# A change to a kernel

A Trainium2 kernel in raw Bass. Each change is traced through the code before it is run; then its result is given, and at the end why.

## The inputs

From the reference program:

~~~python
D_MODEL = 1024
BATCH = 1
SEQ = 1024
DEPTH = 2
N_MIXERS = 2
N_GDN_LAYERS = (DEPTH + N_MIXERS - 1) // N_MIXERS
N_GLA_LAYERS = DEPTH // N_MIXERS
CHUNK = 64
CONV_K = 4
GDN_HEADS = 8
GDN_DK = 128
GDN_DV = 256
GDN_KEY = GDN_HEADS * GDN_DK
GDN_VAL = GDN_HEADS * GDN_DV
GDN_QKV = 2 * GDN_KEY + GDN_VAL
GDN_IN = GDN_QKV + GDN_VAL + 2 * GDN_HEADS
GLA_HEADS = 4
GLA_DK = 128
GLA_DV = 256
GLA_KEY = GLA_HEADS * GLA_DK
GLA_VAL = GLA_HEADS * GLA_DV
GLA_RANK = 16
GLA_GATE_NORM = 16.0
GLA_IN = 2 * GLA_KEY + 2 * GLA_VAL + GLA_RANK
DEEP_ALPHA = (2.0 * DEPTH) ** 0.25
DEEP_BETA = (8.0 * DEPTH) ** -0.25
LN_EPS = 1e-5
RMS_EPS = 1e-6
L2_EPS = 1e-6
DEPTH_2 = 1
N_META = 16
BLOCK = 128
PAD = BLOCK - N_META
WINDOW = 128
A_HEADS = 8
A_KV_HEADS = 2
A_HEAD_DIM = 64
B_HEADS = 8
B_HEAD_DIM = 64
B_Q_RANK = 256
B_KV_RANK = 128
IDX_HEADS = 4
IDX_DIM = 64
TOPK_MAX = 256
N_BUCKETS = 32
MAX_DISTANCE = 128
TOTAL_HEADS = A_HEADS + B_HEADS
EPS = 1e-6
NEG = -1e30
def setup_inputs(seed=0):
    out = dict(first_inputs(seed))
    for name, value in second_inputs(seed + 1).items():
        if name != "x":
            out[name + "_2"] = value
    return out
def setup_inputs(seed=0):
    import zlib
    import numpy as np
    out = dict(_drawn_inputs(seed))
    spreads = {}
    factors = {'gdn_norm_w': 8.0,
     'gla_b_gk': 4.798,
     'gla_norm_w': 8.0,
     'attn_norm_g_2': 3.48,
     'b_gates_2': 8.0,
     'q_norm_g_2': 8.0,
     'kv_norm_g_2': 7.266,
     'idx_k_ln_g_2': 6.475,
     'idx_k_ln_b_2': 8.0,
     'sinks_2': 64.0,
     'rel_bias_2': 2.988,
     'ffn_norm_g_2': 6.584}
    for name, (base, spread) in spreads.items():
        noise = np.random.default_rng([zlib.crc32(name.encode()), seed]).standard_normal(out[name].shape)
        drawn = base * np.exp(spread * noise) if base else spread * noise
        out[name] = jnp.asarray(drawn.astype(out[name].dtype))
    for name, factor in factors.items():
        out[name] = (out[name] * factor).astype(out[name].dtype)
    return out
~~~

## The kernel

This version passes the check below. Parts that the changes do not touch are left out, as marked.

~~~python
import math
from contextlib import ExitStack
import numpy as np
import concourse.bass as bass
from concourse import mybir
F32 = mybir.dt.float32
I32 = mybir.dt.int32
ALU = mybir.AluOpType
ACT = mybir.ActivationFunctionType
AX = mybir.AxisListType
T = 1024
D = 1024
# ... lines 13 to 22 left out
NSLOT = 4
# ... lines 24 to 37 left out
class Queue:
    def __init__(self, sem):
        self.sem, self.ops, self.n, self.seen, self.pending = sem, [], 0, {}, []
    def do(self, fn, after=(), inc=True):
# ... lines 42 to 56 left out
        self.ops.append((waits, fn, inc))
        return (self.sem, self.n)
    def last(self):
        if not self.n:
            return None
        assert self.ops[-1][2]
        return (self.sem, self.n)
def program(nc, I, out, stop_after=None):
    ctx = ExitStack()
    with ctx:
# ... lines 67 to 69 left out
        def sem(name):
            s = ctx.enter_context(nc.semaphore(name))
            sem_names.append(s)
            return len(sem_names) - 1
        PE, AC, DV, PL, SP = (Queue(sem(f"s_{n}")) for n in ("pe", "act", "dve", "pool", "sp"))
        engines = [PE, AC, DV, PL]
        def mm(o, l, r, start, stop, after=(), inc=False):
            return PE.do(lambda e: e.matmul(o, l, r, start=start, stop=stop), after, inc)
        def tr(o, i, ident, after=(), inc=False):
            return PE.do(lambda e: e.transpose(o, i, ident), after, inc)
        def act(o, i, f, after=(), bias=0.0, scale=1.0, acc=None):
            if acc is None:
                return AC.do(lambda e: e.activation(o, i, f, bias=bias, scale=scale), after)
            return AC.do(lambda e: e.activation(o, i, f, bias=bias, scale=scale, accum_out=acc), after)
        def ts(o, i, s1, s2, o0, o1=None, after=(), q=None):
            if o1 is None:
                return (q or DV).do(lambda e: e.tensor_scalar(o, i, s1, None, o0), after)
            return (q or DV).do(lambda e: e.tensor_scalar(o, i, s1, s2, o0, o1), after)
        def stt(o, i0, s, i1, o0, o1, after=()):
            return DV.do(lambda e: e.scalar_tensor_tensor(o, i0, s, i1, o0, o1), after)
        def tt(o, i0, i1, op, after=(), q=None):
            return (q or DV).do(lambda e: e.tensor_tensor(o, i0, i1, op), after)
        def cp(o, i, after=()):
            return DV.do(lambda e: e.tensor_copy(o, i), after)
        def red(o, i, op, after=()):
            return DV.do(lambda e: e.tensor_reduce(o, i, AX.X, op), after)
        def recip(o, i, after=()):
            return DV.do(lambda e: e.reciprocal(o, i), after)
        def mset(o, v, after=(), q=None):
            return (q or PL).do(lambda e: e.memset(o, v), after)
        def asel(o, i, pattern, base, mult, op, fill, after=()):
            return PL.do(lambda e: e.affine_select(out=o, in_=i, compare_op=op, fill=fill, base=base,
                                                   pattern=pattern, channel_multiplier=mult), after)
        dma_sems = {}
        def dma(o, i, key, after=(), q=None):
            if key not in dma_sems:
                dma_sems[key] = [sem(f"d_{key}"), 0]
            s = dma_sems[key]
            prev = (s[0], s[1]) if s[1] else None
            s[1] += 16
# ... lines 110 to 115 stand in the diff
                q.pending.append(all_)
            return all_
        y = sb("y", [128, NT, D])
        slots = [sb(f"w{i}", [128, 4096]) for i in range(NSLOT)]
        xT = sb("xT", [128, 8, T])
        consts = sb("consts", [128, 5 * 128])
        ident, U, ones, U16 = (consts[:, i * 128:(i + 1) * 128] for i in range(4))
# ... lines 123 to 126 left out
        def take(n):
            a = top[0]
            top[0] += n
            assert top[0] <= AR, top[0]
            return arena[:, a:a + n]
# ... lines 132 to 134 left out
        class Banks:
            def __init__(self, ids, pair=False):
                self.ids, self.at, self.pair = ids, 0, pair
            def get(self):
                i = self.ids[self.at % len(self.ids)]
                self.at += 1
                both = [2 * i, 2 * i + 1] if self.pair else [i]
                w = []
                for b in both:
                    assert freed[b] != "held", b
                    w.append(freed[b])
                    freed[b] = "held"
                return (PP[i] if self.pair else bank[i]), w, both
        def give(both, t):
            for b in both:
                freed[b] = t
# ... lines 151 to 154 left out
        def load_next(slot, after):
            i = state["next"]
            if i >= len(plan):
                return
            state["next"] += 1
            n = plan[i][2]
            slab_slot[i] = slot
            slab_ticket[i] = dma(slots[slot][:, 0:n], I["wall"][i, :, 0:n], f"w{slot}", after)
        used = [0]
        def slab(name, idx):
            i = used[0]
            used[0] += 1
            assert plan[i][:2] == (name, idx), (plan[i], name, idx)
            s = slab_slot[i]
# ... lines 169 to 177 stand in the diff
            a = cursor[0]
# ... lines 179 to 185 stand in the diff
        tU = asel(U, U, [[1, 128]], 0, -1, ALU.is_ge, 0.0, t0)
        t0 = mset(U16, 1.0 / 16.0)
        tU16 = asel(U16, U16, [[1, 128]], 0, -1, ALU.is_ge, 0.0, t0)
        tones = mset(ones, 1.0)
        tcm = mset(cm05, -0.5)
        tmask = dma(masks[:, 0:7, :], I["masks"], "masks")
        tconst = [tid, tU, tU16, tones, tcm, tmask]
        def row(o, name, n):
            return dma(o, I[name].partition_broadcast(128), name)
        def col(o, name):
            return dma(o, I[name], name)
        def rsqrt(o, i, after=()):
            n = i.shape[-1]
            return tt(o, i, cm05[0:i.shape[0], 0:n], ALU.pow, [after, tcm], q=PL)
        def interleave(gens):
            live = list(gens)
            while live:
                for g in list(live):
                    for _ in range(g[1]):
                        try:
                            next(g[0])
                        except StopIteration:
                            live.remove(g)
                            break
# ... lines 210 to 216 stand in the diff
                tp = tr(b[:, t * 128:(t + 1) * 128], og[:, t * 128:(t + 1) * 128], ident, [w, t_og, tid], t == 3)
            yield
            t_oT = tt(oT.rearrange("p (j t c) -> p j t c", j=2, t=2), b.rearrange("p (j t c) -> p j t c", j=2, t=2),
                      nwc.unsqueeze(1).unsqueeze(3).to_broadcast([128, 2, 2, 128]), ALU.mult,
                      [tp, t_nw, st.get("oT_read")])
            give(h, t_oT)
            yield
            for hf in range(2):
                b, w, h = ring.get()
                for t in range(4):
                    tp = mm(b, oT[:, t * 128:(t + 1) * 128], wo[:, t * 1024 + hf * 512:t * 1024 + hf * 512 + 512],
# ... lines 228 to 230 left out
                if first:
                    st["y"][n] = stt(yv, yv, ALPHA, b, ALU.mult, ALU.add, [tp, st["y"][n]])
                else:
                    st["y"][n] = tt(yv, yv, b, ALU.add, [tp, st["y"][n]])
                give(h, st["y"][n])
            st["oT_read"] = tp
            fin.append(tp)
        def gate_tile(n, wg, t_wg, gs, ring, fin, gs_free):
            b, w, h = ring.get()
            for k in range(8):
                tp = mm(b, xT[:, k, n * 128:(n + 1) * 128], wg[:, k * 512:(k + 1) * 512], k == 0, k == 7,
                        [w, st["xT"][n], t_wg], k == 7)
                yield
            fin.append(tp)
            t_th = act(gs, b, ACT.Tanh, [tp, gs_free], scale=0.5)
            t_gs = stt(gs, gs, 1.0, b, ALU.add, ALU.mult, t_th)
            st[("gs", n)] = t_gs
            give(h, t_gs)
            st[("gate_mm", n)] = tp
        def gated_norm(o, t_o, rq, gs, t_gs, scr, scr_free, tiny, key):
# ... lines 251 to 257 left out
            if rq is not None:
                t = tt(f, r, rq, ALU.mult, t)
            else:
                f = r
            for j in range(2):
                c = slice(j * 256, (j + 1) * 256)
                t2 = stt(gs[:, c], o[:, c], f[:, j:j + 1], gs[:, c], ALU.mult, ALU.mult, [t, t_gs, t_o])
            st[key] = t2
            return t2, tss
        def layer_norm_tile(n, g_row, b_row, t_rows, tiny):
# ... lines 268 to 272 left out
            t = ts(r[:, 0:1], mv[:, 1:2], 1e-5, None, ALU.add, None, t)
            t = rsqrt(r[:, 1:2], r[:, 0:1], t)
            t = ts(v, v, mv[:, 0:1], r[:, 1:2], ALU.subtract, ALU.mult, [t, ta])
            st["ln_free"] = t
            t = tt(v, v, g_row, ALU.mult, [t, t_rows])
            st["y"][n] = tt(v, v, b_row, ALU.add, t)
        def to_xT(n, src, t_src, pairs, free, gcol=None):
            b, w, h = pairs.get()
            for k in range(8):
                tp = tr(b[:, k * 128:(k + 1) * 128], src[:, k * 128:(k + 1) * 128], ident, [w, t_src], k == 7)
            o = xT[:, :, n * 128:(n + 1) * 128]
            v = b.rearrange("p (k c) -> p k c", k=8)
            if gcol is None:
                st["xT"][n] = act(o, v, ACT.Copy, [tp, free])
            else:
                st["xT"][n] = tt(o, v, gcol.unsqueeze(2).to_broadcast([128, 8, 128]), ALU.mult, [tp, free])
            give(h, st["xT"][n])
# ... lines 290 to 305 stand in the diff
        nwg = sm(2)
        t_nwg = col(nwg, "gdn_nw")
        wba = Wba = sb("wba", [128, 128])
        t_wba = col(wba[:, :], "w_ba")
        alr, dtr = sm(8), sm(8)
        t_al = row(alr, "gdn_a_log", 8)
        t_dt = row(dtr, "gdn_dt_bias", 8)
        beta, gg, gc, eg, ekd, egl = (sm(64) for _ in range(6))
        tmp = sm(64)
        rqk = sm(32)
# ... lines 316 to 359 stand in the diff
            wv, t_wv, s_v = slab("gdn_v", g)
            pairs = Banks([0, 1], pair=True)
            spare = Banks([6])
            vpair = Banks([2], pair=True)
            acc_free = [group_end, group_end]
            sq_b, sq_w, sq_h = spare.get()
            t_qk = []
            t_v = None
            conv = [(wqk, t_wqk, i) for i in range(4)] + [(wv, t_wv, i) for i in range(4)]
            late = []
            def finish_v(i, a, acc, t_s):
                b, w, h = vpair.get()
                for n in range(8):
                    tp = tr(b[:, n * 128:(n + 1) * 128], acc[:, n * 128:(n + 1) * 128], ident, [w, t_s], n == 7)
                hd = 2 * g + i // 2
                t = tt(vtok[:, :, i * 128:(i + 1) * 128], b.rearrange("p (n c) -> p n c", n=8),
                       v3(beta)[:, :, hd:hd + 1].to_broadcast([128, 8, 128]), ALU.mult, [tp, t_beta, group_end])
                give(h, t)
                acc_free[a] = tp
                return t
            def finish_q(i, a, acc, t_s):
                t_sq = act(acc, qk[:, i, :], ACT.Square, [t_s])
                for n in range(8):
                    tp = mm(sq_b[:, i * 8 + n:i * 8 + n + 1], acc[:, n * 128:(n + 1) * 128], ones[:, 0:1], True, True,
                            [sq_w, t_sq], n == 7)
# ... lines 385 to 395 stand in the diff
                    drop(s_v, tp)
                a = i % 2
                acc = accs[a]
                f = g * 8 + i
                t = act(acc, b, ACT.Copy, [tp, acc_free[a], t_cw], scale=cw[:, f, 3:4])
                for s_ in range(1, 4):
                    t = stt(acc[:, s_:], b[:, 0:T - s_], cw[:, f, 3 - s_:4 - s_], acc[:, s_:], ALU.mult, ALU.add, [t, tp])
                give(h, t)
                if i < 4:
                    t_s = act(qk[:, i, :], acc, ACT.Silu, [t, group_end])
                    t_qk.append(t_s)
                    late.append(lambda i=i, a=a, acc=acc, t_s=t_s: t_qk.append(finish_q(i, a, acc, t_s)))
# ... lines 408 to 415 stand in the diff
            t = tt(rqk, rqk, cm05[:, 0:32], ALU.pow, [t, tcm, group_end], q=PL)
            t = ts(rqk[:, 0:16], rqk[:, 0:16], 128.0 ** -0.5, None, ALU.mult, None, t)
            rq = rqk[:, 0:16].rearrange("p (j n) -> p n j", j=2)
            rk = rqk[:, 16:32].rearrange("p (j n) -> p n j", j=2)
            t_r = t
            h0 = 2 * g
            def two(a):
                return v3(a)[:, :, h0:h0 + 2]
            def pj(a):
                return a.rearrange("p (n j) -> p n j", n=8)
            t = tt(pj(s_A), two(beta), rk, ALU.mult, [t_r, t_dec, group_end])
            t2 = tt(pj(s_kbe), pj(s_A), two(eg), ALU.mult, t)
            t3 = tt(pj(s_kd), two(ekd), rk, ALU.mult, t2)
            t4 = cp(pj(tmp16), rq, t3)
            t_sc = [t, t2, t3, t4, t_r]
# ... lines 431 to 438 stand in the diff
                cs = slice(n * 128, (n + 1) * 128)
                prev = rec.get(("T", n - 1))
                prev2 = rec.get(("R", n - 2))
                tu = [ts(rhsU[:, j * 128:(j + 1) * 128], U, v3(gg)[:, n, h0 + j:h0 + j + 1], None, ALU.mult, None,
                         [t_g, tU, prev], q=PL) for j in range(2)]
                b, w, h = tb.get()
                for j in range(2):
                    tp1 = tr(b[:, j * 128:(j + 1) * 128], qk[:, 2 + j, cs], ident, [w, t_all], j == 1)
                tp = mm(b[:, 256:512], ones, rhsU, True, True, tu, True)
# ... lines 448 to 451 left out
                for j in range(2):
                    c = slice(j * 128, (j + 1) * 128)
                    rr.append(ts(dt_[:, c], b[:, 256 + j * 128:384 + j * 128], v3(gc)[:, n, h0 + j:h0 + j + 1], 0.0,
                                 ALU.subtract, ALU.min, [tp, prev, t_dec]))
                for j in range(2):
                    c = slice(j * 128, (j + 1) * 128)
                    t_kbe.append(ts(kbe[:, c], b[:, c], pj(s_kbe)[:, n, j:j + 1], None, ALU.mult, None, [tp1, prev, t_all]))
                t = act(dt_, dt_, ACT.Exp, rr)
                for j in range(2):
                    c = slice(j * 128, (j + 1) * 128)
                    t_kd.append(act(kd[p][:, c], b[:, c], ACT.Copy, [tp1, prev2, t_all, rr, t_kbe],
                                    scale=pj(s_kd)[:, n, j:j + 1]))
                give(h, [t_kd, rr, t_kbe])
                t_D = asel(dt_.rearrange("p (j c) -> p j c", j=2), dt_.rearrange("p (j c) -> p j c", j=2),
                           [[0, 2], [1, 128]], 0, -1, ALU.is_ge, 0.0, t)
                b, w, h = tb.get()
                for j in range(2):
                    mm(b[:, j * 128:(j + 1) * 128], qk[:, 2 + j, cs], qk[:, 2 + j, cs], True, True, [w, t_all])
# ... lines 470 to 542 left out
            def recur(n, fin):
                p = n % 2
                cs = slice(n * 128, (n + 1) * 128)
                ready = rec[("T", n)]
# ... lines 547 to 571 left out
                if n < 7:
# ... lines 573 to 577 left out
                    if n:
                        t_s = [stt(S[:, j * 256:(j + 1) * 256], S[:, j * 256:(j + 1) * 256],
                                   v3(egl)[:, n, h0 + j:h0 + j + 1], b[:, j * 256:(j + 1) * 256], ALU.mult, ALU.add,
                                   [tp, t_S, rec["S_read"]]) for j in range(2)]
                    else:
                        t_s = [cp(S, b, [tp, group_end])]
                    give(h, t_s)
                    rec["S"] = t_s
                b, w, h = rb.get()
                for j in range(2):
                    e = slice(j * 256, (j + 1) * 256)
                    tp = mm(b[:, e], qkT[p][:, j * 128:(j + 1) * 128], vnew[:, e], True, True, [w, t_vn, ready], j == 1)
                rec["vnew_read"] = tp
                rec[("R", n)] = tp
                yield
                if n:
                    t_o = tt(ob, o1s, b, ALU.add, [tp, t_o1, st.get("ob_read")])
                else:
                    t_o = cp(ob, b, [tp, st.get("ob_read")])
                give(h, t_o)
                t_og, rec["o1_read"] = gated_norm(ob, t_o, pj(tmp16)[:, n, :], gs[p], st[("gs", n)], o1s, t_o,
                                                  (ss_, ms_, r_, f_), "gn_free")
                st["ob_read"] = t_og
                rec[("og", n)] = t_og
            rec["banks"] = Banks([6, 7])
            fin = []
            if g == 0:
                st["oT_read"] = None
            def gate(n):
                return gate_tile(n, wg, t_wg, gs[n % 2], fill_ring, fin, [rec.get(("og_read", n - 2)), group_end])
            def emit_out(n):
                yield from norm_out(n, gs[n % 2], rec[("og", n)], wo, t_wo, nwg, t_nwg, oT, fill_ring, g == 0, fin)
                rec[("og_read", n)] = fin[-1]
            def fill(n):
                if n >= 1:
# ... lines 613 to 623 stand in the diff
                if n == 6:
# ... lines 625 to 631 stand in the diff
        pr = Banks([0, 1, 2, 3], pair=True)
        for n in range(8):
            layer_norm_tile(n, gb[0], gb[1], t_rows, ln_tiny)
            to_xT(n, y[:, n, :], st["y"][n], pr, group_end)
        group_end = barrier()
        def finish(t_out):
            names = list(sem_names)
            block = ctx.enter_context(nc.Block())
            def play(q, e):
                for waits, fn, inc in q.ops:
                    for s, v in waits:
                        e.wait_ge(names[s], v)
                    i = fn(e)
# ... lines 645 to 647 left out
            def _(e):
# ... lines 649 to 652 left out
            def _(e):
                play(PE, e)
            @block.vector
            def _(e):
                play(DV, e)
            @block.scalar
            def _(e):
                play(AC, e)
            @block.gpsimd
            def _(e):
                play(PL, e)
        def dump():
            o3 = out.rearrange("(n p) d -> p n d", p=128)
            return [dma(o3, y[:, :, :], "out", [st["y"], barrier()])]
# ... lines 667 to 670 left out
        gk = take(2048).rearrange("p (n c) -> p n c", n=8)
        lowT = take(1024)
        qk = take(4096).rearrange("p (j t) -> p j t", j=4)
        vtok = take(4096).rearrange("p (n e) -> p n e", n=8)
        bb, kdf = take(256), take(256)
        Fs = [take(256), take(256)]
        qe, kd, AT, eb = ([take(256), take(256)] for _ in range(4))
        ob, S, oT = (take(512) for _ in range(3))
        gs = [take(512), take(512)]
        rows = take(512)
        mi = masks[:, :, :].bitcast(I32)
        t_mi = dma(mi, I["imasks"], "mi", group_end)
        wlow = wba[:, :]
        t_wlow = dma(wlow, I["w_low"], "w_ba", group_end)
        wup = rows[0:17, 0:512]
        t_wup = [dma(rows[0:16, 0:512], I["w_up"], "wup", group_end), dma(rows[16:17, 0:512], I["b_gk"], "bgk", group_end)]
        ss_, ms_, r_, f_ = (sm(2) for _ in range(4))
        nwg = sm(2)
        t_nwg = ts(nwg, nwg, 0.5, None, ALU.mult, None, dma(nwg, I["gla_nw"], "gla_nw", group_end))
        pr = Banks([0], pair=True)
        b, w, h = pr.get()
        t_one = mset(lowT[0:32, :], 1.0, group_end)
        for hf in range(2):
            for k in range(8):
                tp = mm(b[0:16, hf * 512:hf * 512 + 512], wlow[:, k * 16:(k + 1) * 16], xT[:, k, hf * 512:hf * 512 + 512],
                        k == 0, k == 7, [w, t_wlow, st["xT"]], hf == 1 and k == 7)
        t_low = act(lowT[0:16, :], b[0:16, :], ACT.Copy, [tp, t_one])
        give(h, t_low)
        t_z = [mset(AT[0], 0.0, group_end), mset(AT[1], 0.0, group_end)]
        gk_end = barrier()
        group_end = gk_end
        for g in range(2):
# ... lines 703 to 708 stand in the diff
                if i == 3:
# ... lines 710 to 738 stand in the diff
            tb = Banks([2, 3, 4, 5])
            rec = {"banks": Banks([6, 7])}
            h0 = 2 * g
            def t_phase(n):
                p = n % 2
                cs = slice(n * 128, (n + 1) * 128)
                prev = rec.get(("T", n - 1))
                prev2 = rec.get(("R", n - 2))
                b, w, h = tb.get()
                for j in range(2):
                    tp = mm(b[:, j * 128:(j + 1) * 128], gk[:, n, j * 128:(j + 1) * 128], U16, True, True,
                            [w, t_gk, tU16], j == 1)
# ... lines 751 to 754 left out
                t_eb = act(eb[p], bb, ACT.Exp, [t_b, prev2])
                t = [ts(kdf[:, j * 128:(j + 1) * 128], bb[:, j * 128:(j + 1) * 128], bb[:, j * 128 + 127:j * 128 + 128],
                        None, ALU.subtract, None, [t_b, prev]) for j in range(2)]
                t_ek = act(kdf, kdf, ACT.Exp, t, scale=-1.0)
                e3 = kdf.rearrange("p (j c) -> p j c", j=2)
                t_qe = tt(qe[p].rearrange("p (j c) -> p j c", j=2), qk[:, 0:2, cs],
                          eb[p].rearrange("p (j c) -> p j c", j=2), ALU.mult, [t_eb, t_qk, prev2])
                t_kf = tt(kdf.rearrange("p (j c) -> p j c", j=2), qk[:, 2:4, cs], e3, ALU.mult, [t_ek, t_qk, prev])
                yield
                b, w, h = tb.get()
                for j in range(2):
                    tp = tr(b[:, j * 128:(j + 1) * 128], kdf[:, j * 128:(j + 1) * 128], ident, [w, t_kf], j == 1)
# ... lines 767 to 769 left out
                b, w, h = tb.get()
                for j in range(2):
                    tp = mm(b[:, j * 128:(j + 1) * 128], qk[:, 2 + j, cs], qk[:, j, cs], True, True, [w, t_qk], j == 1)
                A3 = AT[p].rearrange("p (j c) -> p j c", j=2)
                def pick(l, b, h, tp, t_at):
                    m = mi[:, l, :].unsqueeze(1).to_broadcast([128, 2, 128])
                    d = b[:, 0:256].rearrange("p (j c) -> p j c", j=2)
                    t = DV.do(lambda e: e.copy_predicated(A3, m, d), [tp, t_at, t_mi, prev2, t_z])
                    give(h, t)
# ... lines 779 to 805 stand in the diff
                rec["F0"], rec["F1"] = t_F
                rec[("T", n)] = [t_at, t_kd, t_qe, t_kf, tp]
            def recur(n, fin):
                p = n % 2
                ready = rec[("T", n)]
                rb = rec["banks"]
                t_S = rec.get("S")
                b, w, h = rb.get()
                for j in range(2):
                    e = slice(j * 256, (j + 1) * 256)
                    c = slice(j * 128, (j + 1) * 128)
                    tp = mm(b[:, e], AT[p][:, c], vtok[:, n, e], True, n == 0, [w, ready, t_vs], n == 0 and j == 1)
                    if n:
                        tp = mm(b[:, e], qe[p][:, c], S[:, e], False, True, t_S, j == 1)
                yield
                t_o = cp(ob, b, [tp, st.get("ob_read"), group_end])
                t_og, t_scr = gated_norm(ob, t_o, None, gs[p], st[("gs", n)], b, t_o, (ss_, ms_, r_, f_), "gn_free")
                give(h, [t_og, t_scr])
                st["ob_read"] = [t_og, t_scr]
                rec[("og", n)] = t_og
                t_sr = tp
                if n < 7:
                    b, w, h = rb.get()
                    for j in range(2):
                        e = slice(j * 256, (j + 1) * 256)
                        tp = mm(b[:, e], kd[p][:, j * 128:(j + 1) * 128], vtok[:, n, e], True, True, [w, ready, t_vs], j == 1)
                    yield
                    if n:
                        t_s = [stt(S[:, j * 256:(j + 1) * 256], S[:, j * 256:(j + 1) * 256],
                                   eb[p][:, j * 128 + 127:j * 128 + 128], b[:, j * 256:(j + 1) * 256], ALU.mult, ALU.add,
                                   [tp, t_S, t_sr]) for j in range(2)]
                    else:
                        t_s = [cp(S, b, [tp, group_end])]
                    give(h, t_s)
                    rec["S"] = t_s
                    rec[("R", n)] = [tp, t_s, t_sr]
                else:
                    rec[("R", n)] = [tp]
            fin = []
            def gate(n):
                return gate_tile(n, wg, t_wg, gs[n % 2], fill_ring, fin, [rec.get(("og_read", n - 2)), group_end])
            def emit_out(n):
                yield from norm_out(n, gs[n % 2], rec[("og", n)], wo, t_wo, nwg, t_nwg, oT, fill_ring, g == 0, fin)
                rec[("og_read", n)] = fin[-1]
            def fill(n):
                if n >= 1:
# ... lines 852 to 860 stand in the diff
                if n == 6:
# ... lines 862 to 868 stand in the diff
        cursor[0] = 0
        ln_tiny = (sm(12), sm(2), sm(2))
        for n in range(8):
            layer_norm_tile(n, gb[0], gb[1], t_rows, ln_tiny)
        group_end = barrier()
# ... lines 874 to 880 left out
        ckvT, ikT, akT = take(NKEY), take(NKEY), take(NKEY)
        ckv = take(1152).rearrange("p (n c) -> p n c", n=9)
        av = take(1152).rearrange("p (n c) -> p n c", n=9)
        iqT = take(2048).rearrange("p (t c) -> p t c", t=2)
        aqT = take(4096).rearrange("p (t c) -> p t c", t=4)
        bqnT = take(2048).rearrange("p (t c) -> p t c", t=2)
        mT = take(128)
        free_at = top[0]
        hnb = [take(1024), take(1024)]
        bqn = take(256)
        ikn = [take(128), take(128)]
        vec = [take(384), take(384)]
        rows_b = take(512)
# ... lines 894 to 897 left out
        t_g = dma(gcol, I["attn_g"], "attn_g", group_end)
        t_qng = dma(qng, I["q_norm_g"], "qng", group_end)
        t_kvg = dma(kvg, I["kv_norm_g"].partition_broadcast(128), "kvg", group_end)
# ... lines 901 to 920 left out
        def rms_rows(src, dst, p, t_src, dst_free, tn, n_feat, eps=1e-6):
# ... lines 922 to 939 left out
        ring = Banks([0, 1])
# ... lines 941 to 979 left out
        pairs = Banks([2, 3], pair=True)
# ... lines 981 to 1054 left out
        group_end = barrier()
# ... lines 1056 to 1094 left out
        def swa(i):
            cs = slice(i * 128, (i + 1) * 128)
            k0, ln, bo = (16 + 128 * (i - 1), 256, 0) if i else (0, 144, 112)
            for j in range(4):
# ... lines 1099 to 1122 left out
                first = 128 if i else 16
# ... lines 1124 to 1147 left out
        def index(i):
# ... lines 1149 to 1157 left out
            t_w = []
# ... lines 1159 to 1183 left out
        def mla(i):
# ... lines 1185 to 1206 left out
            def scores(hd):
# ... lines 1208 to 1210 left out
                t_s = []
# ... lines 1212 to 1265 left out
            for hd in range(1, 8):
                gens = [scores(hd), values(hd - 1)]
# ... lines 1268 to 1276 left out
        for i in range(8):
            gens = [(mla(i), 1), (swa(i), 1)]
# ... lines 1279 to 1281 left out
        group_end = barrier()
# ... lines 1283 to 1291 left out
        t_g = dma(gcol, I["ffn_g"], "attn_g", group_end)
# ... lines 1293 to 1298 left out
        ring = Banks([0, 1, 2, 3])
# ... lines 1300 to 1362 left out
        group_end = barrier()
# ... lines 1364 to 1369 left out
        pairs = Banks([0, 1, 2, 3], pair=True)
        for t0_, nt in FF_HALVES:
            t_a = []
# ... lines 1373 to 1384 left out
            ring = Banks([0, 1, 2, 3])
            for n in range(8):
                for hf in range(2):
                    b, w, h = ring.get()
                    for t_ in range(nt):
                        wt, tw, _ = dn[t_ // 4]
# ... lines 1391 to 1444 left out
    for name, g, _ in slab_plan():
# ... lines 1446 to 1526 left out
~~~

## The check

Each version is built for the chip and then run in the instruction-level simulator with its race detector on. The run must end, and the outputs must be finite and agree with the reference within bounds. A version can fail by a data race, a semaphore race, a deadlock, NaN or inf, wrong values, a read of memory that it has not written, or a refusal by the build. The simulator fills memory that was never written with NaN and refuses most reads of bytes that still belong to an earlier tile.

## Change 1, to the kernel above

~~~diff
--- before.py
+++ after.py
@@ -110,6 +110,8 @@
             k = s[0]
             (q or SP).do(lambda e: e.dma_start(o, i).then_inc(sem_names[k], 16), [after, prev], inc=False)
             return (s[0], s[1])
+        def marks():
+            return [q.last() for q in engines]
         def barrier():
             all_ = [q.last() for q in engines]
             for q in engines + [SP]:
@@ -169,9 +171,8 @@
             return slots[s], slab_ticket[i], s
         def drop(s, t):
             load_next(s, t)
-        t_xT = dma(xT[:, :, :], I["xT"], "xT")
-        for i in range(NSLOT):
-            load_next(i, None)
+        t_x0 = dma(xT[:, :, 0:512], I["xT"][:, :, 0:512], "xT0")
+        load_next(0, None)
         small = sb("small", [128, 768])
         cursor = [0]
         def sm(n):
@@ -179,7 +180,6 @@
             cursor[0] += n
             assert cursor[0] <= 768, cursor[0]
             return small[:, a:a + n]
-        t_y = dma(y[:, :, :], I["x"].rearrange("(n p) d -> p n d", p=128), "y")
         t0 = mset(consts[:, 0:128], 0.0)
         tid = asel(ident, ident, [[-1, 128]], 0, 1, ALU.not_equal, 1.0, t0)
         t0 = mset(U, 1.0)
@@ -210,7 +210,7 @@
         def run(g):
             for _ in g:
                 pass
-        st = {"xT": [t_xT] * 8, "y": [t_y] * 8}
+        st = {}
         def norm_out(n, og, t_og, wo, t_wo, nwc, t_nw, oT, ring, first, fin):
             b, w, h = ring.get()
             for t in range(4):
@@ -290,16 +290,16 @@
             return tp
         qk = take(4096).rearrange("p (j t) -> p j t", j=4)
         vtok = take(4096).rearrange("p (n e) -> p n e", n=8)
-        shared = take(2048)
-        accs = [shared[:, 0:1024], shared[:, 1024:2048]]
-        Am = shared[:, 0:1792].rearrange("p (l c) -> p l c", l=7)
-        kbe = shared[:, 1792:2048]
-        rhsU, dt_, BT, A, Wb = (take(256) for _ in range(5))
+        Am = take(1792).rearrange("p (l c) -> p l c", l=7)
+        kbe, rhsU, dt_, BT, A, Wb = (take(256) for _ in range(6))
         kd = [take(256) for _ in range(2)]
         qkT = [take(256) for _ in range(2)]
         nwT = [take(256) for _ in range(2)]
         XX = [take(512) for _ in range(2)]
-        vnew, o1s, ob, S, oT = (take(512) for _ in range(5))
+        shared = take(2048)
+        accs = [shared[:, 0:1024], shared[:, 1024:2048]]
+        vnew, o1s, ob, oT = (shared[:, i * 512:(i + 1) * 512] for i in range(4))
+        S = take(512)
         gs = [take(512) for _ in range(2)]
         cw = sm(128).rearrange("p (t k) -> p t k", t=32)
         t_cw = col(cw, "conv_w")
@@ -316,44 +316,57 @@
         s_kbe, s_kd, s_A, tmp16 = (sm(16) for _ in range(4))
         ss_, ms_, r_, f_ = (sm(2) for _ in range(4))
         ln_tiny = (sm(12), sm(2), sm(2))
+        t_x1 = dma(xT[:, :, 512:1024], I["xT"][:, :, 512:1024], "xT1")
+        st["xT"] = [t_x0] * 4 + [t_x1] * 4
+        for i in range(1, NSLOT):
+            load_next(i, None)
+        st["y"] = [dma(y[:, :, :], I["x"].rearrange("(n p) d -> p n d", p=128), "y")] * 8
         t = ts(nwg, nwg, 0.5, None, ALU.mult, None, t_nwg)
         t_nwg = t
         def v3(a, k=8):
             return a.rearrange("p (n h) -> p n h", n=8)
-        b0 = Banks([6, 7])
-        b, w, h = b0.get()
-        for n in range(8):
-            for k in range(8):
-                tp = mm(b[:, n * 16:(n + 1) * 16], xT[:, k, n * 128:(n + 1) * 128], wba[:, k * 16:(k + 1) * 16],
-                        k == 0, k == 7, [w, t_xT, t_wba], n == 7 and k == 7)
-        bv = b[:, 0:128].rearrange("p (n c) -> p n c", n=8)
-        t_beta = act(v3(beta), bv[:, :, 0:8], ACT.Sigmoid, tp)
-        t_a = tt(v3(gg), bv[:, :, 8:16], dtr.unsqueeze(1).to_broadcast([128, 8, 8]), ALU.add, [tp, t_dt, t_beta])
-        give(h, [t_beta, t_a])
-        t = stt(tmp, gg, -1.0, gg, ALU.mult, ALU.min, t_a)
-        t = act(tmp, tmp, ACT.Exp, t)
-        t = act(tmp, tmp, ACT.Ln, t, bias=1.0)
-        t_sp = stt(gg, gg, 0.0, tmp, ALU.max, ALU.add, t)
-        t_ea = act(alr, alr, ACT.Exp, t_al)
-        t_g = stt(v3(gg), v3(gg), -1.0, alr.unsqueeze(1).to_broadcast([128, 8, 8]), ALU.mult, ALU.mult, [t_sp, t_ea])
-        b, w, h = b0.get()
-        mm(b[:, 0:64], U, gg, True, True, [w, t_g, tU], False)
-        tp = mm(b[:, 64:128], ones, gg, True, True, tones, True)
-        t_gc = cp(gc, b[:, 0:64], tp)
-        t_eg = act(eg, b[:, 0:64], ACT.Exp, [tp, t_gc])
-        t_egl = act(egl, b[:, 64:128], ACT.Exp, tp)
-        t = tt(tmp, b[:, 64:128], gc, ALU.subtract, [tp, t_gc, t_eg, t_egl])
-        give(h, [t, t_egl])
-        t_ekd = act(ekd, tmp, ACT.Exp, t)
-        t_dec = [t_beta, t_gc, t_eg, t_egl, t_ekd]
-        def feature_tile(w, c, width, pairs, after):
+        def decays():
+            b0 = Banks([7])
+            b, w, h = b0.get()
+            for n in range(8):
+                for k in range(8):
+                    tp = mm(b[:, n * 16:(n + 1) * 16], xT[:, k, n * 128:(n + 1) * 128], wba[:, k * 16:(k + 1) * 16],
+                            k == 0, k == 7, [w, st["xT"][n], t_wba], n == 7 and k == 7)
+            bv = b[:, 0:128].rearrange("p (n c) -> p n c", n=8)
+            t_beta = act(v3(beta), bv[:, :, 0:8], ACT.Sigmoid, tp)
+            t_a = tt(v3(gg), bv[:, :, 8:16], dtr.unsqueeze(1).to_broadcast([128, 8, 8]), ALU.add, [tp, t_dt, t_beta])
+            give(h, [t_beta, t_a])
+            t = stt(tmp, gg, -1.0, gg, ALU.mult, ALU.min, t_a)
+            t = act(tmp, tmp, ACT.Exp, t)
+            t = act(tmp, tmp, ACT.Ln, t, bias=1.0)
+            t_sp = stt(gg, gg, 0.0, tmp, ALU.max, ALU.add, t)
+            t_ea = act(alr, alr, ACT.Exp, t_al)
+            t_g = stt(v3(gg), v3(gg), -1.0, alr.unsqueeze(1).to_broadcast([128, 8, 8]), ALU.mult, ALU.mult, [t_sp, t_ea])
+            b, w, h = b0.get()
+            mm(b[:, 0:64], U, gg, True, True, [w, t_g, tU], False)
+            tp = mm(b[:, 64:128], ones, gg, True, True, tones, True)
+            t_gc = cp(gc, b[:, 0:64], tp)
+            t_eg = act(eg, b[:, 0:64], ACT.Exp, [tp, t_gc])
+            t_egl = act(egl, b[:, 64:128], ACT.Exp, tp)
+            t = tt(tmp, b[:, 64:128], gc, ALU.subtract, [tp, t_gc, t_eg, t_egl])
+            give(h, [t, t_egl])
+            t_ekd = act(ekd, tmp, ACT.Exp, t)
+            t_dec = [t_beta, t_gc, t_eg, t_egl, t_ekd]
+            return t_beta, t_g, t_dec
+        def feature_steps(w, c, width, pairs, after, got):
             b, wt, h = pairs.get()
             for hf in range(2):
                 for k in range(8):
+                    if k % 3 == 2:
+                        yield
                     tp = mm(b[:, hf * 512:hf * 512 + 512], w[:, k * width + c:k * width + c + 128],
                             xT[:, k, hf * 512:hf * 512 + 512], k == 0, k == 7,
                             [wt, after, st["xT"][hf * 4:hf * 4 + 4]], hf == 1 and k == 7)
-            return b, tp, h
+            got += [b, tp, h]
+        def feature_tile(w, c, width, pairs, after):
+            got = []
+            run(feature_steps(w, c, width, pairs, after, got))
+            return got
         group_end = None
         for g in range(4):
             wqk, t_wqk, s_qk = slab("gdn_qk", g)
@@ -385,11 +398,12 @@
                 acc_free[a] = tp
                 return tp
             t_vs = []
-            for i, (w_, t_w, c) in enumerate(conv):
-                b, tp, h = feature_tile(w_, c * 128, 512, pairs, t_w)
-                for fn in late:
-                    fn()
-                late = []
+            def convolve(i, w_, t_w, c):
+                got = []
+                yield from feature_steps(w_, c * 128, 512, pairs, t_w, got)
+                b, tp, h = got
+                while late:
+                    late.pop(0)()
                 if i == 3:
                     drop(s_qk, tp)
                 if i == 7:
@@ -408,8 +422,12 @@
                 else:
                     t_s = act(acc, acc, ACT.Silu, t)
                     late.append(lambda i=i, a=a, acc=acc, t_s=t_s: t_vs.append(finish_v(i - 4, a, acc, t_s)))
-            for fn in late:
-                fn()
+            for i in range(4):
+                run(convolve(i, *conv[i]))
+            if g == 0:
+                t_beta, t_g, t_dec = decays()
+            while late:
+                late.pop(0)()
             t = ts(rqk, sq_b[:, 0:32], 1e-6, None, ALU.add, None, t_qk)
             give(sq_h, t)
             rtmp = tmp[:, 0:32]
@@ -431,8 +449,8 @@
             wg, t_wg, s_g = slab("gdn_gate", g)
             wo, t_wo, s_o = slab("gdn_out", g)
             fill_ring = Banks([0, 1])
-            tb = Banks([2, 3, 4, 5])
-            t_all = [t_qk, t_sc, t_vs]
+            tb = Banks([6, 7])
+            t_all = [t_qk, t_sc]
             rec = {}
             def t_phase(n):
                 p = n % 2
@@ -613,11 +631,18 @@
                     yield from emit_out(n - 1)
                 if n + 1 < 8:
                     yield from gate(n + 1)
-            for k_ in range(8):
-                st.pop(("gs", k_), None)
-            interleave([(t_phase(0), 1), (gate(0), 1)])
+            def values_steps():
+                for i in range(4, 8):
+                    yield from convolve(i, *conv[i])
+                while late:
+                    late.pop(0)()
+            def first():
+                yield from gate(0)
+                yield from recur(0, fin)
+            interleave([(t_phase(0), 1), (values_steps(), 1)])
+            tb = Banks([2, 3, 4, 5])
             for n in range(8):
-                gens = [(recur(n, fin), 1), (fill(n), 1)]
+                gens = [(recur(n, fin) if n else first(), 1), (fill(n), 1)]
                 if n + 1 < 8:
                     gens.insert(0, (t_phase(n + 1), 1))
                 interleave(gens)
@@ -625,7 +650,8 @@
                     drop(s_g, st[("gate_mm", 7)])
             run(emit_out(7))
             drop(s_o, fin[-1])
-            group_end = barrier()
+            group_end = marks()
+        group_end = barrier()
         gb = [accs[0], accs[1]]
         t_rows = [dma(gb[0], I["ln_g0"].partition_broadcast(128), "lng", group_end),
                   dma(gb[1], I["ln_b0"].partition_broadcast(128), "lnb", group_end)]
@@ -703,6 +729,20 @@
             wqk, t_wqk, s_qk = slab("gla_qk", g)
             wv, t_wv, s_v = slab("gla_v", g)
             pairs = Banks([0, 1], pair=True)
+            ring = Banks([6, 7])
+            t_gk = []
+            for n in range(8):
+                b, w, h = ring.get()
+                tp = mm(b[:, 0:256], lowT[0:17, n * 128:(n + 1) * 128], wup[:, g * 256:(g + 1) * 256], True, True,
+                        [w, t_low, t_wup], True)
+                t_gk.append(cp(gk[:, n, :], b[:, 0:256], [tp, group_end]))
+                give(h, t_gk[-1])
+            g2 = gk.rearrange("p n c -> p (n c)")
+            x2 = vtok.rearrange("p n e -> p (n e)")[:, 0:2048]
+            t = stt(x2, g2, -1.0, g2, ALU.mult, ALU.min, [t_gk, group_end])
+            t = act(x2, x2, ACT.Exp, t)
+            t = act(x2, x2, ACT.Ln, t, bias=1.0)
+            t_gk = stt(g2, g2, 0.0, x2, ALU.min, ALU.subtract, t)
             t_qk = []
             for i in range(4):
                 b, tp, h = feature_tile(wqk, i * 128, 512, pairs, t_wqk)
@@ -710,29 +750,19 @@
                     drop(s_qk, tp)
                 t_qk.append(act(qk[:, i, :], b, ACT.Copy, [tp, group_end], scale=128.0 ** -0.5 if i < 2 else 1.0))
                 give(h, t_qk[-1])
-            ring = Banks([6, 7])
-            t_gk = []
-            for n in range(8):
-                b, w, h = ring.get()
-                tp = mm(b[:, 0:256], lowT[0:17, n * 128:(n + 1) * 128], wup[:, g * 256:(g + 1) * 256], True, True,
-                        [w, t_low, t_wup], True)
-                x_ = Fs[n % 2]
-                t = cp(gk[:, n, :], b[:, 0:256], [tp, group_end])
-                give(h, t)
-                t = stt(x_, gk[:, n, :], -1.0, gk[:, n, :], ALU.mult, ALU.min, [t, t_gk[n - 2] if n > 1 else None, group_end])
-                t = act(x_, x_, ACT.Exp, t)
-                t = act(x_, x_, ACT.Ln, t, bias=1.0)
-                t_gk.append(stt(gk[:, n, :], gk[:, n, :], 0.0, x_, ALU.min, ALU.subtract, t))
             ring = Banks([4, 5])
             t_vs = []
-            for n in range(8):
-                b, w, h = ring.get()
-                for k in range(8):
-                    tp = mm(b, xT[:, k, n * 128:(n + 1) * 128], wv[:, k * 512:(k + 1) * 512], k == 0, k == 7,
-                            [w, t_wv, st["xT"][n]], k == 7)
-                t_vs.append(cp(vtok[:, n, :], b, [tp, group_end]))
-                give(h, t_vs[-1])
-            drop(s_v, tp)
+            def values_steps():
+                for n in range(8):
+                    b, w, h = ring.get()
+                    for k in range(8):
+                        tp = mm(b, xT[:, k, n * 128:(n + 1) * 128], wv[:, k * 512:(k + 1) * 512], k == 0, k == 7,
+                                [w, t_wv, st["xT"][n]], k == 7)
+                        if k % 2:
+                            yield
+                    t_vs.append(cp(vtok[:, n, :], b, [tp, group_end, t_gk]))
+                    give(h, t_vs[-1])
+                drop(s_v, tp)
             wg, t_wg, s_g = slab("gla_gate", g)
             wo, t_wo, s_o = slab("gla_out", g)
             fill_ring = Banks([0, 1])
@@ -779,27 +809,34 @@
                     return t
                 t_at = pick(7, b, h, tp, None)
                 yield
-                t_F = [[rec.get("F0"), t_gk], [rec.get("F1"), t_gk]]
-                for l in range(7):
+                t_F = [rec.get("F0"), rec.get("F1")]
+                def prepare(l):
                     m_ = 1 << l
                     x_ = 128 // m_
+                    F_ = Fs[l % 2]
                     bv = bb.rearrange("p (x t m) -> p x t m", t=2, m=m_)
-                    Fv = Fs[l % 2].rearrange("p (x t m) -> p x t m", t=2, m=m_)
+                    Fv = F_.rearrange("p (x t m) -> p x t m", t=2, m=m_)
                     ref = bv[:, :, 0, m_ - 1:m_].to_broadcast([128, x_, m_])
                     t_e = [tt(Fv[:, :, 0, :], ref, bv[:, :, 0, :], ALU.subtract, [t_b, t_F[l % 2]]),
                            tt(Fv[:, :, 1, :], bv[:, :, 1, :], ref, ALU.subtract, [t_b, t_F[l % 2]])]
-                    t_e = act(Fs[l % 2], Fs[l % 2], ACT.Exp, t_e)
+                    t_e = act(F_, F_, ACT.Exp, t_e)
                     t_f = []
                     for half, lo in ((0, 2), (1, 0)):
                         for j in range(2):
                             src = qk[:, lo + j, cs].rearrange("p (x t m) -> p x t m", t=2, m=m_)[:, :, half, :]
                             xs = slice(j * (x_ // 2), (j + 1) * (x_ // 2))
-                            t_f.append(tt(Fv[:, xs, half, :], src, Fv[:, xs, half, :], ALU.mult,
-                                          [t_e, t_qk, t_F[l % 2]]))
+                            t_f.append(tt(Fv[:, xs, half, :], src, Fv[:, xs, half, :], ALU.mult, [t_e, t_qk]))
+                    return t_f
+                ready = {0: prepare(0)}
+                for l in range(7):
+                    yield
+                    if l < 6:
+                        ready[l + 1] = prepare(l + 1)
+                    yield
                     b, w, h = tb.get()
                     for j in range(2):
                         f_ap = Fs[l % 2][:, j * 128:(j + 1) * 128]
-                        tp = mm(b[:, j * 128:(j + 1) * 128], f_ap, f_ap, True, True, [w, t_f], j == 1)
+                        tp = mm(b[:, j * 128:(j + 1) * 128], f_ap, f_ap, True, True, [w, ready[l]], j == 1)
                     t_F[l % 2] = tp
                     yield
                     t_at = pick(l, b, h, tp, t_at)
@@ -852,9 +889,14 @@
                     yield from emit_out(n - 1)
                 if n + 1 < 8:
                     yield from gate(n + 1)
-            interleave([(t_phase(0), 1), (gate(0), 1)])
+            def first():
+                yield from gate(0)
+                yield from recur(0, fin)
+            tb = Banks([6, 7])
+            interleave([(t_phase(0), 1), (values_steps(), 1)])
+            tb = Banks([2, 3, 4, 5])
             for n in range(8):
-                gens = [(recur(n, fin), 1), (fill(n), 1)]
+                gens = [(recur(n, fin) if n else first(), 1), (fill(n), 1)]
                 if n + 1 < 8:
                     gens.insert(0, (t_phase(n + 1), 1))
                 interleave(gens)
@@ -862,7 +904,8 @@
                     drop(s_g, st[("gate_mm", 7)])
             run(emit_out(7))
             drop(s_o, fin[-1])
-            group_end = barrier()
+            group_end = marks()
+        group_end = barrier()
         gb = [arena[:, 0:1024], arena[:, 1024:2048]]
         t_rows = [dma(gb[0], I["ln_g1"].partition_broadcast(128), "lng", group_end),
                   dma(gb[1], I["ln_b1"].partition_broadcast(128), "lnb", group_end)]
~~~

### Trace

1. Hunks in order.
- `marks()`: the four engines' last tickets, with no pending waits.
- xT load: two halves, keys `xT0`/`xT1`; only slab 0 is loaded first.
- y load and `st` filling: moved later.
- Arena: `Am`, `kbe` get their own space; `vnew, o1s, ob, oT` now alias `accs`.
- `decays()`: former inline code, on bank 7 alone. `feature_steps`: a generator.
- `convolve`: q/k tiles run at once, v tiles beside `t_phase(0)`. `tb` is banks 6,7 there; `t_vs` leaves `t_all`.
- `first()`: gate(0) then recur(0). `marks()` replaces the per-group barrier.
- GLA: gate computed first with scratch in `vtok`; values as a generator; `prepare(l)` one level ahead; same tb and marks changes.

2. Arena size. Before: qk 4096 + vtok 4096 + shared 2048 + 5x256 + 6x256 + 2x512 + 5x512 + 2x512 = 17664 columns. After: 8192 + 1792 + 6x256 + 1536 + 1024 + 2048 + 512 + 1024 = 17664. Equal, so the `take` assert closes it.

3. Loads. Does any name vanish that is still used? `t_xT` was read in the decay block, now `st["xT"][n]`; `t_y` only in `st`. `st["xT"]` and `st["y"]` are set before the group loop. Matmuls with hf=0 wait `st["xT"][0:4]`=t_x0, hf=1 waits t_x1; decays waits per n. Slabs 1..3 are loaded before `slab` is called. The two halves use separate semaphores. Closed.

4. `decays()` runs at g=0 after convolve(0..3). Its outputs first matter in finish_v (`t_beta`), `two(beta)` and the t_phase, all later. finish_q needs none. Bank 7 is held by nobody: `spare` holds 6, pairs hold 0..3. `tmp` is its own scratch; the remaining `rtmp` slice is not written in the printed lines. Closed.

5. Conv order. For i=4, acc 0: `acc_free[0]` is finish_q(2)'s PE ticket, finish_q(2) having run in convolve(3). finish_q(3) runs in the `while late` after decays. For i=5, `acc_free[1]` is that ticket. For i=7, finish_v(6) runs first, then i=7 writes acc 1 after finish_v(5), which ran in convolve(6). The last finish_v runs at the end of values_steps. Closed.

6. Banks in the first interleave: t_phase(0) on 6,7; pairs on 0..3; vpair on 4,5. `give(sq_h, t)` frees 6 beforehand and decays frees 7. Could t_phase(0) hold three banks at once and trip the `"held"` assert? The printed parts give one bank before getting the next; original lines 470 to 542 are left out, so their peak is unseen. In the second interleave tb is 2..5, gate(0) and gate(1) take 0 and 1, recur(0) takes 6,7. No overlap, and each get carries the freed ticket.

7. vtok without `t_vs` in `t_all`. Who orders recur(0)'s read of vtok (its opening lines left out) after finish_v's DVE writes? The interleave puts t_phase(1) first, and gate(0) spends eight yields before recur(0). In that time t_phase(1) uses PE on DVE products emitted after the last finish_v, and its ring reaches banks 4,5 if it makes a third get; freed[4] is finish_v's last ticket. PE waiting for such a DVE count precedes recur(0)'s matmuls in queue order. So the order holds even if recur does not name `t_vs`. t_phase reading vtok itself is not shown; its printed operands include qk, U, ones and gg products.

8. Aliasing inside one group. vnew and o1s occupy acc 0, ob and oT occupy acc 1. Last acc readers are finish_v's PE transposes. recur(0)'s matmuls are emitted later on PE; the Trainium skill states (TensorE) that matmuls complete in program order and a transpose is a matmul mode. `t_o = cp(ob, b, [tp, ...])` waits such a matmul; o1s as `scr` waits `t_o`; oT waits `tp` of norm_out's transposes. The DVE vtok multiply does not read acc. vnew is read by a later matmul, with its writing line left out, but it must follow the first recur matmul to have data. Closed as far as printed.

9. Aliasing across groups. Group 1's first act into acc 0 waits `acc_free = [group_end, group_end]`, the last tickets of PE, AC, DV, PL after `emit_out(7)`. All uses of vnew, o1s, ob and oT are before it. Closed.

10. Other buffers without the barrier. Does an engine write early in group 1 without having waited for group 0?
- ACT: its first op waits group_end.
- DVE: conv ops chain from that ACT op; `s_A` waits group_end itself. `rqk` waits t_qk, which chains through it.
- Pool: `rhsU` at n=0 has `[t_g, tU, prev]` with prev None, although PE read rhsU in group 0. Earlier on Pool stands `tt(rqk, ..., ALU.pow, [t, tcm, group_end], q=PL)`, so the queue has already waited for PE. Closed.
- PE writes only PSUM, through `freed`.
- SP: slab reloads wait the last reading matmul.
The assert in `last()` needs an incrementing final op, as at the former barrier in the same place.

11. Slab order. gate and out are taken before v is dropped. In g=0 they are plan entries 2,3, loaded at the start; drops still go qk, v, gate, out, loading 4..7. Plan asserts hold.

12. gs. Removing the pops: recur(0) follows gate(0) inside `first()`; recur(n) follows gate(n) from fill(n-1). gate(1) writes gs[1], gate(0) gs[0]. No stale ticket is used.

13. GLA gate. `x2` is the first 2048 of vtok's 4096 columns; g2 is 8x256=2048. The copies into gk wait group_end, x2 waits `[t_gk, group_end]`. Vtok copies then wait `[tp, group_end, t_gk]`, where `t_gk` is the final stt that read x2. It is already rebound when the generator runs. Arithmetic is the same expression, min(z,0) minus ln(1+exp(-|z|)). Banks 6,7 are given back before t_phase(0). `ring` is [4,5] when values_steps executes.

14. `prepare`. l=0 writes Fs[0] after t_F[0] (previous tile's matmul). At l=1, prepare(2) rewrites Fs[0] and waits `t_F[0]`=the l=0 matmul. At l=5, prepare(6) waits l=4's. l=6 prepares nothing. The multiplies wait t_e, which follows the subtractions. rec keeps F0=l 6, F1=l 5. `rec[("T", n)]` holds l=6's tp, which follows prepare(6)'s reads of bb, so the next bb write is ordered. With n=0 of g=1, F waits are None, but DVE waited group_end at the gk copies, and t_b is in the waits.

15. GLA recur names `t_vs` in both vtok matmuls. AT at n=0 of g=1 is written by DVE, which already waited group_end. ACT writes follow qk acts with group_end. Closed.

16. Deadlock: every wait names a ticket of an earlier emitted op, so emission order satisfies all queues.

17. Weighing: no fault is found. The riskiest new access is vnew/o1s/ob/oT over accs, closed by group_end in `acc_free` and PE order before `t_o`. The residual risk is the unseen t_phase lines: a third bank held under Banks([6,7]), or a vtok read there. A pass is expected.

Verdict before the run: it passes the check (chance of passing: 82 in 100).

### Result

The version failed with a data race.

~~~text
RaceCondition: Single-core race (core 0)
READ(consts) without proper synchronization with prior op WRITE(consts) which is Pool instruction #12, but this READ is only synchronized with Pool instructions through #4.
Prior Instruction I-20196 :  PL Memset out=[dt.float32@consts_set+256:[[640, 128], [1, 128]]] mode=Const constant=1065353216  update:S[s_pool]++1
Current Instruction I-503 :  PE Matmult wait:S[s_act]>=3 out=[dt.float32@pp3_set:[[1024, 128], [1, 1]]] in=[dt.float32@consts_set+256:[[640, 128], [1, 1]], dt.float32@arena_set+14080:[[17792, 128], [1, 128]]] start_tensor_calc=True stop_tensor_calc=True tile_size=(128, 128) tile_position=(0, 0) 
~~~

## Trying a fix

The prior write is Pool #12, the memset of 1.0 to `consts` from column 256, that is `ones`. The current read is PE's matmul waiting `s_act>=3`: activation Copy, Silu, then `finish_q`'s Square, with acc 0 at arena column 14080 as the other operand. PE is ordered only through Pool #4. Before the change, the inline decay matmul waited `tones` on PE ahead of every convolution. Moving it into `decays()`, called after `convolve` 0 to 3, puts `finish_q(0)` to `finish_q(2)` first, with only `[sq_w, t_sq]`. PE must wait `tones` before its first read of `ones`, so the repair belongs in `finish_q`. The `finish_v` and `t_phase` uses of `ident` and `ones` are emitted after `decays()` has waited `tones`, so they need nothing.

~~~diff
--- before.py
+++ after.py
@@ -395,5 +395,5 @@
                 for n in range(8):
                     tp = mm(sq_b[:, i * 8 + n:i * 8 + n + 1], acc[:, n * 128:(n + 1) * 128], ones[:, 0:1], True, True,
-                            [sq_w, t_sq], n == 7)
+                            [sq_w, t_sq, tones], n == 7)
                 acc_free[a] = tp
                 return tp
~~~

`finish_q(0)` now makes PE wait the Pool memset of `ones`; queue order carries this to later uses. The memset has no dependence on PE, so no deadlock arises, and no memory or bank is added. A hidden second fault remains possible: recur(0)'s left-out read of `vtok` without `t_vs` in `t_all`, or a bank still held in the left-out `t_phase` lines. The build and the simulator reached this matmul, which makes the bank fault unlikely. A pass is likely. Chance of passing: 85 in 100.

The patched version passed the check.

The run confirms that ordering `finish_q` behind `tones` clears the race; the patched version was not run on a chip. The patch cures the fault and gives up no part of the change: the first `finish_q` matmul waits for one memset, which names no ticket of its own. The forecast's remarks on `recur(0)` and the `t_phase` banks rest on left-out lines; the passing run found no fault there. No printed line needs the same mending.

## Why change 1 failed

The rule that decides the case is that a read on one engine has to be synchronized with the earlier write on another. It comes from the race message, and the Trainium skill's architecture overview says that engines synchronize only through semaphores.

Before the change, the decay block's `mm(b[:, 64:128], ones, gg, True, True, tones, True)` gave the PE queue that wait.

On a chip the hazard is real, since nothing orders the pair. Whether Pool would actually finish late was not run: the matmul also waits behind `xT` and slab DMAs, so harm is unclear.

The trace in hindsight. Step 4 went wrong. It followed the outputs of `decays()` and closed with "finish_q needs none", assuming that a moved block protects only its results. It did not ask which waits PE lost by running the block later.

The printed code invites that question: `finish_q` passes `ones[:, 0:1]` and names no ticket for it, and `late` runs it from inside `convolve`.

Step 16 asked only for deadlock, and step 17 took its riskiest access from the aliasing, so neither revisited the constants. Step 10 checked cross-group reuse but not first reads in group 0. The arena sum of step 2 stands: both layouts total 17664.

To carry over. When a block moves later in a queue's program, list the waits it carried and, for each operation that now precedes it on that engine, check that everything it reads or writes, constants included, is still covered by a wait. Consumers of the block's outputs are not the only dependents.
